# A change to a kernel

A Trainium2 kernel in Tile. Each change is traced through the code before it is run; then its result is given, and at the end why.

## The inputs

From the reference program:

~~~python
D_MODEL = 1024
BATCH = 1
SEQ = 1024
DEPTH = 1
N_Q_HEADS = 8
N_KV_HEADS = 2
HEAD_DIM = 64
WINDOW = 128
ATTN_BLOCK = WINDOW
ROPE_THETA = 10000.0
MLSTM_HEADS = 4
MLSTM_HEAD_DIM = 128
MLSTM_CHUNK = 64
CONV_WIDTH = 4
D_FF = -(-8 * D_MODEL // (3 * 256)) * 256
NORM_EPS = 1e-6
ATTN_Q_WIDTH = N_Q_HEADS * HEAD_DIM
ATTN_KV_WIDTH = N_KV_HEADS * HEAD_DIM
MLSTM_WIDTH = MLSTM_HEADS * MLSTM_HEAD_DIM
IN_SPLIT_SIZES = (ATTN_Q_WIDTH, ATTN_KV_WIDTH, ATTN_KV_WIDTH,
                  MLSTM_WIDTH, MLSTM_WIDTH, MLSTM_WIDTH, MLSTM_WIDTH,
                  MLSTM_HEADS, MLSTM_HEADS, D_MODEL, D_MODEL)
IN_WIDTH = sum(IN_SPLIT_SIZES)
RET_HEADS = 8
DSA_HEADS = 8
RET_WIDTH = RET_HEADS * HEAD_DIM
DSA_WIDTH = DSA_HEADS * HEAD_DIM
MIX_WIDTH = RET_WIDTH + DSA_WIDTH
IDX_HEADS = 8
IDX_DIM = 64
TOPK_MAX = 256
RET_CHUNK = 128
Q_BLOCK = 128
D_FF_2 = 2816
CONV_WIDTH_2 = 3
EPS = 1e-6
_drawn_inputs = setup_inputs
def setup_inputs(seed=0):
    out = dict(first_inputs(seed))
    for name, value in second_inputs(seed + 1).items():
        if name != "x":
            out[name + "_2"] = value
    return out
def setup_inputs(seed=0):
    import zlib
    import numpy as np
    out = dict(_drawn_inputs(seed))
    spreads = {}
    factors = {'conv_b': 8.0,
     'attn_sinks': 7.722,
     'mix_norm_post_2': 4.027,
     'ffn_norm_pre_2': 3.753,
     'ffn_norm_post_2': 5.511,
     'conv_b_2': 7.57}
    for name, (base, spread) in spreads.items():
        noise = np.random.default_rng([zlib.crc32(name.encode()), seed]).standard_normal(out[name].shape)
        drawn = base * np.exp(spread * noise) if base else spread * noise
        out[name] = __import__('jax').numpy.asarray(drawn.astype(out[name].dtype))
    for name, factor in factors.items():
        out[name] = (out[name] * factor).astype(out[name].dtype)
    return out
~~~

## The kernel

This version passes the check below. Parts that the changes do not touch are left out, as marked.

~~~python
import itertools
import math
from contextlib import ExitStack
import numpy as np
import concourse.bass as bass
from concourse import mybir
F32 = mybir.dt.float32
F32R = mybir.dt.float32r
BF16 = mybir.dt.bfloat16
I32 = mybir.dt.int32
AF = mybir.ActivationFunctionType
ALU = mybir.AluOpType
AX = mybir.AxisListType
P = 128
S = 1024
D = 1024
NT = S // P
KT = D // P
NF = 22
EPS = 1e-6
HALF = 512
R_BADA, R_GPREM, R_GPOSTM, R_GPREF, R_GPOSTF = 0, 6, 7, 8, 9
R_MPRE2, R_MPOST2, R_FPRE2, R_FPOST2 = 10, 11, 12, 13
C_CONV2W, C_CONV2B = 0, 3 * 2 * NF
C_CONVW = C_CONV2B + 2 * NF
# ... lines 26 to 29 left out
NCOLS = C_BADA + 16
# ... lines 31 to 48 left out
class Steps:
    def __init__(self):
        self.now, self.due, self.quota = 0, {}, 0.0
    def at(self, lag, fn, early=False):
        self.due.setdefault((self.now + lag, early), []).append(fn)
    def run(self, early=False):
        for fn in self.due.pop((self.now, early), []):
            fn()
class Builder:
    def __init__(self, tc, I, out, dbg=None):
        self.tc, self.nc, self.I, self.out, self.dbg = tc, tc.nc, I, out, dbg or {}
    def pool(self, es, name, bufs=1, space=None):
        kw = dict(name=name, bufs=bufs, reuse_waits="tile")
        if space is not None:
            kw["space"] = space
        return es.enter_context(self.tc.tile_pool(**kw))
    def setup(self, es):
        nc = self.nc
        self.big = self.pool(es, "big", 3)
        self.wp = self.pool(es, "wp")
        self.cp = self.pool(es, "cp")
        self.rows = self.pool(es, "rows", 3)
        self.psp = es.enter_context(self.tc.tile_pool(name="psp", bufs=8, space=bass.MemoryType.PSUM))
        self.dram = es.enter_context(self.tc.tile_pool(name="dram", bufs=1, space=bass.MemoryType.DRAM))
        self.ident = self.cp.tile([P, P], F32, name="ident")
        nc.sync.dma_start(self.ident, self.I["ident"])
        self.cols = self.cp.tile([P, NCOLS], F32, name="cols")
# ... lines 76 to 84 left out
    def ps(self):
        return self.psp.tile([P, 512], F32, tag="pa", bufs=3, name="pa")
    def pd(self):
        return self.psp.tile([P, 512], F32, tag="pd", bufs=4, name="pd")
    def bigtile(self, shape, dt):
        return self.big.tile(shape, dt, tag="big", name="big")
    def mm3(self, ps, lh, ll, rh, rl, start, stop):
        mm = self.nc.tensor.matmul
        mm(ps, lh, rh, start=start, stop=False)
        mm(ps, lh, rl, start=False, stop=False)
        mm(ps, ll, rh, start=False, stop=stop)
    def row(self, src):
        t = self.rows.tile([P, D], F32, tag="row", name="row")
        self.nc.sync.dma_start(t, src.partition_broadcast(P))
        return t
    def rstd(self, pool, ssum, n, width, eps=EPS):
        nc = self.nc
        v = pool.tile([P, width], F32, tag="rs_v", bufs=8, name="rs_v")
        nc.vector.tensor_scalar(v, ssum, 1.0 / n, eps, op0=ALU.mult, op1=ALU.add)
        r = pool.tile([P, width], F32, tag="rs_r", bufs=8, name="rs_r")
        nc.gpsimd.tensor_tensor(out=r, in0=v, in1=self.mhalf[:, :width], op=ALU.pow)
        return r
    def transpose_split(self, x, tbl, big, kt0, nkt):
        nc = self.nc
        for g in range(0, nkt, 4):
            ps = self.ps()
            for k in range(4):
                nc.tensor.transpose(ps[:, k * P : (k + 1) * P], x[:, (g + k) * P : (g + k + 1) * P], self.ident)
            src = ps.rearrange("p (k t) -> p k t", k=4)
# ... lines 114 to 126 stand in the diff
            steps.at(math.ceil(lag), fn, early=lag != int(lag))
        def run(slots):
            for slot in slots:
                steps.run(early=True)
# ... lines 131 to 146 stand in the diff
                nc.vector.scalar_tensor_tensor(x, y, r, x, op0=ALU.mult, op1=ALU.add)
# ... lines 148 to 159 stand in the diff
            if tb % 4 == 0:
# ... lines 161 to 167 stand in the diff
            square(ps[:, :256], sss[:, tb, u : u + 1])
        def proj(u, tb):
            def slot():
                part(u, tb, self.tok_major(bigs, tb, *W["o", u], 256))
                if u == 3:
# ... lines 173 to 249 stand in the diff
                self.mm3(ps, hidden[f][:, 0, tok], hidden[f][:, 1, tok], w[0][:, cw], w[1][:, cw], n == 0, n == len(fs) - 1)
            a = acc[0][:, tb, c * 512 : (c + 1) * 512]
            if gs[0] == 0:
                nc.vector.tensor_copy(a, ps)
            else:
                nc.vector.tensor_add(a, a, ps)
# ... lines 256 to 286 stand in the diff
                nc.sync.dma_start(xs[:, tb, :], x_mid[tb * P : (tb + 1) * P, :])
            halves = [slice(c * 512, (c + 1) * 512) for c in range(2)]
            ready = []
            def store(tb, y, r, parts):
                x = xs[:, tb, :]
# ... lines 292 to 322 stand in the diff
            if c:
                end(tb)
        def second(tb):
            both(g[1:], tb)
            end(tb)
        n = 4
        slots = [lambda tb=tb: both(g[:1], tb) for tb in range(n, NT)]
        slots += [lambda tb=tb, c=c: merged(tb, c) for tb in range(n) for c in range(2)]
        lead = [lambda tb=tb: fn(tb, self.tok_major(nxt, tb, *W[unit], 256)) for tb in range(NT)]
        k = len(slots)
        slots += [lambda tb=tb: second(tb) for tb in range(n, NT)]
        for i in range(3):
            slots.insert(k + 2 + 2 * i, lead[i])
        slots += lead[3:]
        at = {0: lambda: fetch("dn", G - 1, (1, 2, 2, 3)),
              5: lambda: fetch(*unit, (k - 5, k - 5, k - 4, k - 4), lo_engine=lambda i: nc.vector if i % 2 else nc.gpsimd),
# ... lines 339 to 344 stand in the diff
        tile = lambda: self.rows.tile([P, D], F32, tag="row", name="row")
        g = (R_GPOSTM, None, R_GPREF, R_GPOSTF)[j]
        c0 = D * (2 + j)
        acc = tile()
        nc.gpsimd.memset(acc, 0.0)
        nc.sync.dma_start(acc[0:1, :], self.I["b_ada"][:, c0 : c0 + D])
        raws = []
        for k in range(KT + 1):
            if k < KT:
                raws.append(tile())
                nc.sync.dma_start(raws[k], self.I["w_ada"][k * P : (k + 1) * P, c0 : c0 + D])
            if k:
                nc.vector.scalar_tensor_tensor(acc, raws[k - 1], self.ccol[:, k - 1 : k], acc, op0=ALU.mult, op1=ALU.add)
                yield
        if g is not None:
            gv = tile()
            nc.sync.dma_start(gv[0:1, :], self.I["rowvecs"][g : g + 1, :])
        for c in range(2):
            cs = slice(c * 512, (c + 1) * 512)
            ps = self.pd()
            nc.tensor.matmul(ps, self.ones, acc[:, cs], start=True, stop=True)
            if g is None:
                nc.vector.tensor_copy(acc[0:1, cs], ps[0:1, :])
            else:
                nc.vector.scalar_tensor_tensor(acc[0:1, cs], ps[0:1, :], 1.0 if j == 2 else 0.0, gv[0:1, cs], op0=ALU.add, op1=ALU.mult)
            yield
        nc.sync.dma_start(self.modrow[j : j + 1, :], acc[0:1, :])
    def first_unit(self, steps, pool, gp):
        nc, I = self.nc, self.I
        xs = self.bigtile([P, NT, D], F32)
        xt = self.bigtile([P, KT, S], F32)
        ss = pool.tile([P, NT], F32, name="n1_ss")
# ... lines 377 to 380 left out
        for tb in range(NT):
# ... lines 382 to 401 left out
        for _ in range(4):
            load()
        def stat(tb):
            junk = pool.tile([P, D], BF16, tag="junk", bufs=1, name="junk")
# ... lines 406 to 409 left out
        def scale(tb):
            nc.vector.tensor_scalar(xs[:, tb, :], xs[:, tb, :], ss[:, tb : tb + 1], None, op0=ALU.mult)
        def turn(tb):
            for g in range(2):
# ... lines 414 to 417 left out
                dst, src = xt[:, g * 4 : g * 4 + 4, tb * P : (tb + 1) * P], ps.rearrange("p (k t) -> p k t", k=4)
# ... lines 419 to 426 left out
        for _ in range(4):
            steps.run(early=True)
            steps.now += 1
        bigs = [self.bigtile([P, 2, KT, HALF], F32R) for _ in range(2)]
        sums = self.ps().rearrange("p (s i j n) -> p s i j n", s=4, i=2, j=2)
        pss = [self.pd() if tb < 4 else self.psp.tile([P, 512], F32, tag="py", bufs=1, name="py") if tb == 4 else self.ps() for tb in range(NT - 1)]
# ... lines 433 to 460 left out
        def product(tb, k, ps):
            h, c, tok = tb // 4, slice(k * 264, (k + 1) * 264), slice(tb % 4 * P, (tb % 4 + 1) * P)
            self.mm3(ps[:, :264], bigs[h][:, 0, k, tok], bigs[h][:, 1, k, tok], w[0][:, c], w[1][:, c], k == 0, k == KT - 1)
# ... lines 464 to 481 left out
        def last():
            ps = self.ps()
            for k in range(KT):
                product(NT - 1, k, ps)
            return ps
        return bigs, pss, last, w2
    def tok_major(self, bigs, tb, wh, wl, n):
        big, tok = bigs[tb // 4], slice(tb % 4 * P, (tb % 4 + 1) * P)
        ps = self.pd()
# ... lines 491 to 494 left out
    def weights_later(self, steps, src, lags, n=2048, lo_engine=None, dst=None, hi_engine=None):
        nc = self.nc
        raw = self.wp.tile([P, n], F32, tag="raw", bufs=1, name="raw")
# ... lines 498 to 511 left out
        for i, lag in enumerate(lags):
# ... lines 513 to 515 left out
        return self.mx.tile([P, 256], F32, tag="t1k", bufs=self.rings[0], name=name)
    def t2k(self, name, dt=F32):
        return self.mx.tile([P, 512], dt, tag="t2k", bufs=self.rings[1], name=name)
# ... lines 519 to 541 left out
        for h, dst in enumerate(dsts):
# ... lines 543 to 546 left out
        st = self.t2k("qs", F32R)
# ... lines 548 to 552 left out
    def stack_heads(self, st, dst, dve=False):
        nc = self.nc
        ps = self.ps()
# ... lines 556 to 577 left out
        for scale in (4096.0, 1.0):
# ... lines 579 to 585 left out
        cs = self.rows.tile([P, 2, NT, 64], F32, tag="row", name="cs1")
# ... lines 587 to 625 left out
            def turn():
                it["qt"] = self.t2k("qt", F32R)
                self.stack_heads(it["q"], it["qt"])
# ... lines 629 to 651 left out
            def scale():
                den = it["den"]
                nc.vector.reciprocal(den, den)
                for a in range(2):
                    s = it["s"][a][:, : 2 * n].rearrange("p (j t) -> p j t", j=2)
                    nc.gpsimd.tensor_tensor(out=s, in0=s, in1=den[:, 2 * a : 2 * a + 2, None].to_broadcast([P, 2, n]), op=ALU.mult)
# ... lines 658 to 676 left out
            def finish():
                yt = self.t1k("yt")
                nc.scalar.activation(yt, it["y"][:, :256], AF.Copy)
                nc.sync.dma_start(self.ya[:, 2 * g : 2 * g + 2, tb * P : (tb + 1) * P], yt.rearrange("p (j t) -> p j t", j=2))
# ... lines 681 to 691 left out
        rows = self.bigtile([P, 8, S], F32)
        ig, f, e, b, m, t5 = (rows[0:H, i, :] for i in range(6))
        for kind, dst in enumerate((ig, f)):
# ... lines 695 to 702 left out
        nc.scalar.activation(e, e, AF.Exp, scale=-1.0)
# ... lines 704 to 709 left out
        nc.scalar.activation(e, e, AF.Ln, bias=1.0)
# ... lines 711 to 758 left out
        ps = self.ps()
# ... lines 760 to 772 left out
            raw = self.mx.tile([P, 3 + HALF], F32, tag="craw", bufs=2, name="craw")
# ... lines 774 to 786 left out
        st = {"qk": qk, "tho": tho}
# ... lines 788 to 900 left out
        self.nc.scalar.activation(tg, ps, AF.Tanh, scale=0.5)
# ... lines 902 to 904 left out
        raw = self.rows.tile([P, S], F32, tag="row", name="yraw")
# ... lines 906 to 911 left out
        def fetch(j, h):
            f, tok = 2 * u + j, slice(h * HALF, (h + 1) * HALF)
            ts[j, h] = []
            for b in range(2):
                tg = self.mx.tile([P, HALF], F32, tag=f"mtg{b}", bufs=3 - b, name="mtg")
                nc.sync.dma_start(tg, (self.tga, self.tgm)[b][:, f, tok])
                ts[j, h].append(tg)
# ... lines 919 to 945 left out
        steps = Steps()
        seq = [("qa", 0), ("qa", 1)]
# ... lines 948 to 951 left out
        def tick(body, pace=1.0):
# ... lines 953 to 990 left out
                                def body():
                                    ps = self.pd()
                                    tok = slice(h * HALF, (h + 1) * HALF)
                                    for k in range(4):
                                        c = slice(b * 1024 + k * 256 + j * P, b * 1024 + k * 256 + (j + 1) * P)
                                        self.mm3(ps, w[0][:, c], w[1][:, c], ys[b][:, 0, k, tok], ys[b][:, 1, k, tok], k == 0, k == 3)
                                    part(j, h, b, ps)
# ... lines 998 to 1032 left out
                                def body():
                                    for k in range(4 * half, 4 * half + 4):
                                        c = slice(k * 256 + j * P, k * 256 + (j + 1) * P)
                                        self.mm3(ps, w[0][:, c], w[1][:, c], bigs[h][:, 0, k, :], bigs[h][:, 1, k, :], k == 0, k == KT - 1)
                                    if half:
                                        fn(j, h, ps)
# ... lines 1039 to 1053 left out
        nc, I = self.nc, self.I
# ... lines 1055 to 1075 left out
        nc, I = self.nc, self.I
# ... lines 1077 to 1105 left out
                rl = self.rows.tile([P, S], F32, tag="row", name="rl")
# ... lines 1107 to 1135 left out
        for i, tb in enumerate(tbs):
# ... lines 1137 to 1160 left out
        order = [i for i in reversed(range(n))]
# ... lines 1162 to 1174 left out
        lo, hi, up = (tile(k, I32) for k in ("lo", "hi", "up"))
        lo, hi, ua = lo[:, a0:], hi[:, a0:], up[:, a0:]
        nc.vector.tensor_scalar(lo, ta, 0xFFFF, None, op0=ALU.bitwise_and)
        nc.vector.tensor_scalar(lo, lo, 1.0, None, op0=ALU.add)
        nc.vector.tensor_scalar(hi, ta, 16, 0xFFFF, op0=ALU.logical_shift_right, op1=ALU.bitwise_and)
        nc.vector.tensor_scalar(ua, lo, 16, None, op0=ALU.logical_shift_right)
        nc.vector.tensor_tensor(out=hi, in0=hi, in1=ua, op=ALU.add)
        nc.vector.tensor_scalar(lo, lo, 0xFFFF, None, op0=ALU.bitwise_and)
        nc.vector.scalar_tensor_tensor(ua, hi, 16, lo, op0=ALU.logical_shift_left, op1=ALU.bitwise_or)
# ... lines 1184 to 1196 left out
        for i, tb in reversed(list(enumerate(tbs))):
# ... lines 1198 to 1200 left out
            eq = self.rows.tile([P, S], F32, tag="row", name="tk_eq")
            cum = self.rows.tile([P, S], F32, tag="row", name="tk_cum")
# ... lines 1203 to 1224 left out
        def turn(v, dst, tb):
            ps = self.ps()
            for j in range(2):
                nc.tensor.transpose(ps[:, j * P : (j + 1) * P], v[:, j * P : (j + 1) * P], self.ident)
            nc.scalar.activation(dst[:, :, tb * P : (tb + 1) * P], ps[:, :256].rearrange("p (j t) -> p j t", j=2), AF.Copy)
# ... lines 1230 to 1295 left out
        def finish(tb, o):
            ps = self.ps()
            for j in range(2):
                nc.tensor.transpose(ps[:, j * P : (j + 1) * P], o[:, j * P : (j + 1) * P], self.ident)
            yt = self.t1k("ryt")
            nc.scalar.activation(yt, ps[:, :256], AF.Copy)
            nc.sync.dma_start(self.ret[:, 2 * g : 2 * g + 2, tb * P : (tb + 1) * P], yt.rearrange("p (j t) -> p j t", j=2))
# ... lines 1303 to 1308 left out
    def sparse_load(self, steps, k, qts, lags, dve=False):
# ... lines 1310 to 1312 left out
            def fetch():
                q.append(self.rows.tile([P, 512], F32, tag="row", name="daq"))
                self.nc.sync.dma_start(q[0], self.aq[tb * P : (tb + 1) * P, :])
# ... lines 1316 to 1321 left out
        for i, tb in enumerate((NT - 1 - k, k)):
# ... lines 1323 to 1352 left out
        def scale(s, den):
            nc.vector.reciprocal(den, den)
            o = 0
            for i, tb in enumerate(tbs):
                n = (tb + 1) * P
                nc.gpsimd.tensor_tensor(out=s[:, o : o + n], in0=s[:, o : o + n], in1=den[:, i : i + 1].to_broadcast([P, n]), op=ALU.mult)
                o += n
# ... lines 1360 to 1374 left out
                    pos[tb] = self.psp.tile([P, 512], F32, tag="py", bufs=1, name="py") if tb == tbs[0] else self.pd()
# ... lines 1376 to 1385 left out
        def finish(tb):
            src = pos[tb].rearrange("p (k t) -> p k t", k=4)
            tok = slice(tb % 4 * P, (tb % 4 + 1) * P)
            hi = out[tb // 4][:, 0, 4:8, tok]
            nc.scalar.activation(hi, src, AF.Copy)
            nc.vector.tensor_sub(out[tb // 4][:, 1, 4:8, tok], src, hi.bitcast(F32))
        return head
    def block2_mixer(self, bigs, w):
# ... lines 1394 to 1396 left out
        with ExitStack() as es:
# ... lines 1398 to 1421 left out
            units = [("kx", 0), ("iq", 0), ("iq", 1), ("aq", 1)] + [(n, g) for g in range(2) for n in ("rq", "rk", "rv", "rg")]
            ret = None
            quota = 0
            for i, (name, g) in enumerate(units):
                tbs = range(2 if name == "iq" else 0, NT)
                m = len(tbs)
                if name == "kx":
                    fn = self.index_unit(steps, kit)
                elif name == "iq":
                    fn = self.index_scores(steps, g, kit, qring, isc)
                elif name == "aq":
                    fn = self.sparse_queries(g)
                else:
                    if name == "rq":
                        ret = self.retention_units(steps, g)
                    fn = ret[name]
                nxt = units[i + 1] if i + 1 < len(units) else ("wout2", 0)
# ... lines 1439 to 1461 left out
            def ret_part(i, eng):
                h, kt = divmod(i, 4)
                raw = self.rows.tile([P, HALF], F32, tag="row", name="rraw")
                nc.sync.dma_start(raw, self.ret[:, kt, h * HALF : (h + 1) * HALF])
                hi = out[h][:, 0, kt, :]
                nc.scalar.activation(hi, raw, AF.Copy)
                eng.tensor_tensor(out=out[h][:, 1, kt, :], in0=raw, in1=hi.bitcast(F32), op=ALU.subtract)
            for k in range(NT // 2):
                head = self.sparse_pair(steps, k, qts, sring, pring, isc, out)
                for h in range(8):
                    if h == 0 and k < NT // 2 - 1:
                        nxt = load(k + 1, ((0, 1, 3, 5, 7), (3, 4, 6, 8, 10)))
# ... lines 1474 to 1477 left out
                    steps.run()
                    if k and h in (0, 7):
                        ret_part(2 * k - 2 + h // 7, nc.gpsimd)
                    steps.now += 1
                qts = nxt
            for i in (6, 7):
                ret_part(i, nc.vector)
            held = {}
            while steps.due:
                steps.run(early=True)
                if len(held) < 3:
                    held[len(held)] = self.tok_major(out, len(held), *w, 256)
                steps.run()
                steps.now += 1
        return out, held, (w, w2)
    def run(self):
        I = self.I
        vec = lambda i: self.row(I["rowvecs"][i : i + 1, :])
        mod = lambda i: self.row(self.modrow[i : i + 1, :])
        with ExitStack() as es:
            self.setup(es)
            x1 = self.dram.tile([S, D], F32, name="x1_d")
            x2 = self.dram.tile([S, D], F32, name="x2_d")
            x3 = self.dram.tile([S, D], F32, name="x3_d")
            self.aq = self.dram.tile([S, 512], F32, name="aq_d")
# ... lines 1503 to 1523 stand in the diff
    w = w[:, cols]
    return np.ascontiguousarray(w.reshape(-1, P, w.shape[1]).transpose(1, 0, 2)).reshape(P, -1)
# ... lines 1526 to 1532 stand in the diff
    t, n = {}, 0
    for name, count in (("qa", 2), ("pair0", 4), ("pair1", 4), ("ga", 4), ("gm", 4), ("br", 4), ("wout", 4), ("gu", NF),
                        ("dn", NF // 2), ("kx", 1), ("iq", 2), ("aq", 2), ("rq", 2), ("rk", 2), ("rv", 2), ("rg", 2),
                        ("wout2", 4), ("gu2", NF), ("dn2", NF // 2)):
        t[name] = n
        n += count
    return t
UNITS = _unit_table()
def host_arrays(inp):
    a = {k: np.asarray(v) for k, v in inp.items()}
    f = np.float32
    groups = []
    def add(name, units):
        assert UNITS[name] == sum(len(g) for g in groups)
        groups.append(units)
    w = a["w_in"][0]
    add("qa", _pairs(w[:, 0:512], 2))
    for p in range(2):
        add(f"pair{p}", [_unit(w, slice(768 + j * 512 + p * 256, 768 + j * 512 + (p + 1) * 256)) for j in range(4)])
    add("ga", _pairs(w[:, 2824:3848], 4))
    add("gm", _pairs(w[:, 3848:4872], 4))
    wa, wm = a["w_branch_attn"][0], a["w_branch_mlstm"][0]
    add("br", [np.concatenate([x, y], 1) for x, y in zip(_pairs(wa, 4), _pairs(wm, 4))])
    add("wout", _pairs(a["w_out"][0], 4))
    add("gu", _gate_up(a["w_ffn_gate"][0], a["w_ffn_up"][0]))
    add("dn", _down(a["w_ffn_down"][0]))
# ... lines 1559 to 1623 left out
~~~

## The check

Each version is built for the chip and then run in the instruction-level simulator with its race detector on. The run must end, and the outputs must be finite and agree with the reference within bounds. A version can fail by a data race, a semaphore race, a deadlock, NaN or inf, wrong values, a read of memory that it has not written, or a refusal by the build. The simulator fills memory that was never written with NaN and refuses most reads of bytes that still belong to an earlier tile. Tile gives a tile its slot at its first write; tiles of one tag take their slots in the order in which the code first writes them, while other ready work may be reordered; a deadlock over slots is found when the kernel is built.

## Change 1, to the kernel above

~~~diff
--- before.py
+++ after.py
@@ -114,13 +114,19 @@
             hi, lo = (big[:, i, kt0 + g : kt0 + g + 4, tbl * P : (tbl + 1) * P] for i in range(2))
             nc.scalar.activation(hi, src, AF.Copy)
             nc.vector.tensor_sub(lo, src, hi.bitcast(F32))
-    def dense(self, pool, bigs, held, w0, names, x_src, x_mid, x_dst, rows, rows2, conv, ahead=None):
+    def dense(self, name, bigs, held, w0, names, x_src, x_mid, x_dst, rows, rows2, conv, ahead=None):
         nc = self.nc
         steps = Steps()
         W = {("o", i): w for i, w in enumerate(w0)}
         src = lambda kind, i: self.I["wu"][UNITS[names.get(kind, kind)] + i]
         grow, arow, shift = rows
-        mid, nxt = [], []
+        nxt = []
+        esx, eso = ExitStack(), ExitStack()
+        px = self.pool(esx, name + "x")
+        ring = 4 if conv else 6
+        raws = [px.tile([P, 2 + S], F32, name=f"craw{j}") for j in range(2)] if conv else None
+        h_d = self.dram.tile([NF, P, S], F32, name=name + "_h")
+        t_d = self.dram.tile([3, P, D], F32, name=name + "_t")
         def fetch(kind, i, lags, **kw):
             W[kind, i] = self.weights_later(steps, src(kind, i), lags, **kw)
         def after(lag, fn):
@@ -131,16 +137,22 @@
                 slot()
                 steps.run()
                 steps.now += 1
+        pools = {"c": px, "o": self.pool(eso, name + "o")}
         def load(tb, x):
-            xin = pool.tile([P, D], F32, tag="xin", bufs=2 if conv else 3, name="xin")
+            xin = pools["o"].tile([P, D], F32, tag="xin", bufs=2, name="xin")
             nc.sync.dma_start(xin, x[tb * P : (tb + 1) * P, :])
             return xin
+        def temp(nm="wt"):
+            return px.tile([P, HALF], F32, tag="wt", bufs=ring, name=nm)
         def square(x, ss):
-            junk = pool.tile([P, D], BF16, tag="junk", bufs=1, name="junk")
+            if pools["c"] is px:
+                junk = px.tile([P, D], BF16, tag="wt", bufs=ring, name="junk")
+            else:
+                junk = pools["c"].tile([P, D], BF16, tag="junk", bufs=1, name="junk")
             nc.scalar.activation(junk[:, : x.shape[1]], x, AF.Square, accum_out=ss)
         def column(tag, width=1):
-            return pool.tile([P, width], F32, tag=tag, bufs=8, name=tag)
-        def residual(tb, y, r, xin, dst, row, shift, lags):
+            return pools["c"].tile([P, width], F32, tag=tag, bufs=8, name=tag)
+        def residual(tb, y, r, xin, dst, row, shift, lags, out=None, ready=None):
             ss = column("ss")
             def add():
                 x = xin()
@@ -148,12 +160,15 @@
                 nc.sync.dma_start(dst[tb * P : (tb + 1) * P, :], x)
                 if row is not None:
                     square(x, ss)
-                    after(lags[1], lambda: scale(x, self.rstd(pool, ss, D, 1)))
+                    after(lags[1], lambda: scale(x, self.rstd(pools["c"], ss, D, 1)))
             def scale(x, r2):
                 def apply():
-                    nc.vector.scalar_tensor_tensor(y, x, r2, row, op0=ALU.mult, op1=ALU.mult)
+                    o = x if out else y
+                    nc.vector.scalar_tensor_tensor(o, x, r2, row, op0=ALU.mult, op1=ALU.mult)
                     if shift is not None:
-                        nc.gpsimd.tensor_tensor(out=y, in0=y, in1=shift, op=ALU.add)
+                        (nc.vector if out else nc.gpsimd).tensor_tensor(out=o, in0=o, in1=shift, op=ALU.add)
+                    if out:
+                        out[tb] = o
                 after(lags[2], apply)
             after(lags[0], add)
         def turn(x, tb, dst):
@@ -161,7 +176,8 @@
                 dst.append(self.bigtile([P, 2, KT, HALF], F32R))
             self.transpose_split(x[:, tb, :], tb % 4, dst[-1], 0, KT)
         mix = self.bigtile([P, NT, D], F32)
-        sss = pool.tile([P, NT, 4], F32, name="mss")
+        sss = px.tile([P, NT, 4], F32, name="mss")
+        yrow = {tb: mix[:, tb, :] for tb in range(NT - 2)}
         def part(u, tb, ps):
             c = slice(u * 256, (u + 1) * 256)
             nc.vector.tensor_mul(mix[:, tb, c], ps[:, :256], grow[:, c])
@@ -173,77 +189,262 @@
                     xin = load(tb, x_src)
                     ss = column("ss")
                     nc.vector.reduce_sum(ss, sss[:, tb, :], axis=AX.X)
-                    residual(tb, mix[:, tb, :], self.rstd(pool, ss, D, 1), lambda: xin, x_mid, arow, shift, (1, 1, 0.5))
-                    if tb == 3:
-                        for i in range(4):
-                            after(2 * i + 0.5, lambda t=i: turn(mix, t, mid))
-                    if tb == 7:
-                        for i in range(4):
-                            after(2 * i + 0.5, lambda t=4 + i: turn(mix, t, mid))
+                    residual(tb, mix[:, tb, :], self.rstd(pools["c"], ss, D, 1), lambda: xin, x_mid, arow, shift, (1, 1, 0.5),
+                             out=yrow if tb >= NT - 2 else None)
             return slot
-        def hid_tile(shape):
-            return pool.tile(shape, F32R, tag="hid", bufs=4, name="hid")
+        X, xt = {}, {}
+        def combo(m):
+            if m not in X:
+                if m == 3:
+                    X[m] = px.tile([P, 2, 4, HALF], F32R, name="xq")
+                else:
+                    pair = {1: (1, 2), 2: (1, 2), 5: (5, 6), 6: (5, 6), 7: (7, 4), 4: (7, 4)}[m]
+                    t = self.bigtile([P, 2, 2, 4, HALF], F32R)
+                    for i, j in enumerate(pair):
+                        X[j] = t[:, i]
+            return X[m]
+        def block(m, p):
+            e, o = 2 * p, 2 * p + 1
+            tb, half = {1: (e, 0), 2: (e, 1), 3: (o, 1), 5: (e, 0), 6: (o, 1), 7: (o, 0), 4: (e, 1)}[m]
+            return yrow[tb][:, half * HALF : (half + 1) * HALF]
+        def turn_block(m, p):
+            dst = combo(m)
+            s = xt[p][:, (m == 4) * HALF : (m == 4) * HALF + HALF] if m in (7, 4) and p in xt else block(m, p)
+            ps = self.ps()
+            for k in range(4):
+                nc.tensor.transpose(ps[:, k * P : (k + 1) * P], s[:, k * P : (k + 1) * P], self.ident)
+            v = ps.rearrange("p (k t) -> p k t", k=4)
+            hi, lo = (dst[:, i, :, p * P : (p + 1) * P] for i in range(2))
+            nc.scalar.activation(hi, v, AF.Copy)
+            nc.vector.tensor_sub(lo, v, hi.bitcast(F32))
+        def combine(p, eng):
+            e, o = yrow[2 * p], yrow[2 * p + 1]
+            e1, e2, o1, o2 = e[:, :HALF], e[:, HALF:], o[:, :HALF], o[:, HALF:]
+            for out, a, b in ((e1, o1, e1), (o1, o2, o1), (o2, o2, e1), (e2, e2, o2)):
+                eng.tensor_tensor(out=out, in0=a, in1=b, op=ALU.subtract)
+            if p < 3:
+                nc.sync.dma_start(t_d[p, :, :HALF], o1)
+                nc.sync.dma_start(t_d[p, :, HALF:], e2)
+        def back(p):
+            xt[p] = self.rows.tile([P, D], F32, tag="row", name="xt")
+            nc.sync.dma_start(xt[p], t_d[p])
+        tags = itertools.cycle(["wx", "whi", "wlo", "whi", "wlo"])
+        quarters = {"n": 0}
+        raw, sums, wq = {}, {}, {}
+        def raw_load(f):
+            raw[f] = self.wp.tile([P, 2048], F32, tag="raw", bufs=1, name="raw")
+            nc.sync.dma_start(raw[f], src("gu", f))
+        def prep(f, m, eng):
+            n = quarters["n"]
+            quarters["n"] += 1
+            if n % 2 == 0:
+                tag = next(tags)
+                pl, bufs = (px, 1) if tag == "wx" else (self.wp, 2)
+                quarters["t"] = pl.tile([P, 2, 2, HALF], F32R, tag=tag, bufs=bufs, name=tag)
+            w = wq[f, m] = quarters["t"][:, n % 2]
+            a11, a12, a21, a22 = (raw[f][:, i * HALF : (i + 1) * HALF] for i in range(4))
+            sub = lambda a, b, op=ALU.subtract: total(a, b, op)
+            def total(a, b, op):
+                t = px.tile([P, HALF], F32, tag="ws", bufs=3, name="ws")
+                nc.vector.tensor_tensor(out=t, in0=a, in1=b, op=op)
+                return t
+            if m in (6, 5, 3) and (f, 5) not in sums:
+                sums[f, 5] = sub(a21, a22, ALU.add)
+                sums[f, 6] = sub(sums[f, 5], a11)
+            if m == 3:
+                sums[f, 3] = sub(a12, sums[f, 6])
+            if m == 7:
+                sums[f, 7] = sub(a11, a21)
+            s = {1: a11, 2: a12, 4: a22}.get(m)
+            if s is None:
+                s = sums[f, m]
+            nc.scalar.activation(w[:, 0], s, AF.Copy)
+            eng.tensor_tensor(out=w[:, 1], in0=s, in1=w[:, 0].bitcast(F32), op=ALU.subtract)
+        banks, tt = {}, {}
+        even = lambda x: x.rearrange("p (b e t) -> p b e t", e=2, t=P)[:, :, 0]
+        odd = lambda x: x.rearrange("p (b e t) -> p b e t", e=2, t=P)[:, :, 1]
+        four = lambda x: x.rearrange("p (b t) -> p b t", t=P)
+        def multiply(f, m, c=slice(0, HALF)):
+            b = {1: "A", 2: "A", 6: "B", 7: "B", 4: "B", 5: "Z", 3: "Z"}[m]
+            first = (f, b) not in banks
+            if first:
+                banks[f, b] = self.ps() if b == "B" else self.pd()
+            ps, w, x = banks[f, b], wq[f, m], X[m]
+            for k in range(4):
+                lh, ll = w[:, 0, k * P : (k + 1) * P], w[:, 1, k * P : (k + 1) * P]
+                for i, (l, r) in enumerate(((lh, x[:, 0, k, c]), (lh, x[:, 1, k, c]), (ll, x[:, 0, k, c]))):
+                    nc.tensor.matmul(ps[:, c], l, r, start=first and k == 0 and i == 0, stop=k == 3 and i == 2, skip_group_check=True)
+        def plus(out, a, b, op=ALU.add):
+            nc.vector.tensor_tensor(out=out, in0=a, in1=b, op=op)
+        def after_product(f, m, special=False, c=slice(0, HALF)):
+            A, B, Z = (banks.get((f, k)) for k in "ABZ")
+            t = tt.setdefault(f, {})
+            if m == 1:
+                if "t1" not in t:
+                    t["t1"] = temp()
+                nc.scalar.activation(t["t1"][:, c], A[:, c], AF.Copy)
+            elif m == 3 and special:
+                if "p3" not in t:
+                    t["p3"] = temp()
+                nc.scalar.activation(t["p3"][:, c], Z[:, c], AF.Copy)
+            elif m == 6:
+                t["u2"] = temp()
+                plus(t["u2"], t["t1"], B)
+                if special:
+                    c12(f)
+            elif m == 7:
+                t["w"] = temp()
+                plus(t["w"], t["t1"], B)
+                if special:
+                    plus(t["w"], t["w"], t["p3"], ALU.subtract)
+                if conv:
+                    plus(odd(raws[1][:, 2:]), four(t["w"]), four(Z))
+                else:
+                    plus(t["w"], t["w"], Z)
+                    if special:
+                        product(f, 1)
+            elif m == 2:
+                if conv:
+                    nc.scalar.activation(even(raws[0][:, 2:]), four(A), AF.Copy)
+                else:
+                    t["sg"] = temp()
+                    nc.scalar.activation(t["sg"], A, AF.Silu)
+            elif m == 3:
+                c12(f)
+                if not conv:
+                    product(f, 1)
+            elif m == 4:
+                if conv:
+                    plus(even(raws[1][:, 2:]), four(t["t1"]), four(B))
+                else:
+                    plus(t["t1"], t["t1"], B)
+                    product(f, 0)
+        def c12(f):
+            t, Z = tt[f], banks[f, "Z"]
+            if conv:
+                plus(odd(raws[0][:, 2:]), four(t["u2"]), four(Z))
+            else:
+                plus(t["u2"], t["u2"], Z)
+                nc.scalar.activation(t["u2"], t["u2"], AF.Silu)
+        def product(f, o):
+            t = tt[f]
+            h, u = (t["u2"], t["w"]) if o else (t["sg"], t["t1"])
+            (nc.gpsimd if o else nc.vector).tensor_tensor(out=h, in0=h, in1=u, op=ALU.mult)
+            nc.sync.dma_start(h_d[f, :, o * HALF : (o + 1) * HALF], h)
+        def conv_start(f, j):
+            col = j * NF + f
+            cv = tt[f]["cv", j] = pools["v"].tile([P, S], F32, tag=f"cv{j}", bufs=1, name="cv")
+            nc.scalar.activation(cv, raws[j][:, 2:], AF.Identity, scale=self.cols[:, C_CONV2W + 4 * NF + col : C_CONV2W + 4 * NF + col + 1],
+                                 bias=self.cols[:, C_CONV2B + col : C_CONV2B + col + 1])
+        def conv_taps(f, j):
+            col = j * NF + f
+            cv = tt[f]["cv", j]
+            for i in (1, 0):
+                wc = self.cols[:, C_CONV2W + i * 2 * NF + col : C_CONV2W + i * 2 * NF + col + 1]
+                nc.vector.scalar_tensor_tensor(cv, raws[j][:, i : i + S], wc, cv, op0=ALU.mult, op1=ALU.add)
+            if j == 0:
+                nc.scalar.activation(cv, cv, AF.Silu)
+        def conv_end(f):
+            g, u = tt[f]["cv", 0], tt[f]["cv", 1]
+            nc.vector.tensor_tensor(out=g, in0=g, in1=u, op=ALU.mult)
+            nc.sync.dma_start(h_d[f], g)
         for tb, ps in held.items():
             part(0, tb, ps)
         first = [tb for tb in (5, 6, 7, 0, 1, 2, 3, 4) if tb not in held] if held else list(range(NT))
         slots = [(0, tb) for tb in first] + [(1, tb) for tb in range(NT)]
         slots += [(2, 0), (2, 1), (3, 0), (3, 1)] + [(u, tb) for tb in range(2, NT) for u in (2, 3)]
-        calls = {(1, 0): lambda: fetch("o", 2, (1, 2, 3, 4)), (1, 5): lambda: fetch("o", 3, (3, 3, 4, 4)),
-                 (3, 1): lambda: fetch("gu", 0, (4, 5, 6, 7), dst=hid_tile), (2, 6): lambda: fetch("gu", 1, (4, 5, 6, 7))}
+        calls = {(1, 0): [lambda: fetch("o", 2, (1, 2, 3, 4))], (1, 5): [lambda: fetch("o", 3, (3, 3, 4, 4))]}
         if ("o", 1) not in W:
-            calls[0, 0] = lambda: fetch("o", 1, range(4, 8))
-        run([(lambda s=s: (calls.get(s, int)(), proj(*s)())) for s in slots])
-        hidden, acc = {}, []
-        rows2 = rows2()
-        raws = [pool.tile([P, 2 + HALF], F32, name=f"craw{j}") for j in range(2)] if conv else None
-        def gate_up(f):
-            w = W["gu", f]
-            pss, cs, ends = {}, {}, {}
-            def convolve(h, j, ps):
-                col = j * NF + f
-                wc = [self.cols[:, C_CONV2W + i * 2 * NF + col : C_CONV2W + i * 2 * NF + col + 1] for i in range(3)]
-                bc = self.cols[:, C_CONV2B + col : C_CONV2B + col + 1]
-                raw = raws[j]
-                if h == 0:
-                    nc.gpsimd.memset(raw[:, 0:2], 0.0)
-                else:
-                    nc.gpsimd.tensor_copy(raw[:, 0:2], ends[j])
-                nc.scalar.activation(raw[:, 2:], ps, AF.Copy)
-                if h == 0:
-                    ends[j] = pool.tile([P, 2], F32, tag=f"end{j}", bufs=2, name="cend")
-                    nc.gpsimd.tensor_copy(ends[j], raw[:, HALF : HALF + 2])
-                cv = cs[j] = pool.tile([P, HALF], F32, tag=f"cv{j}", bufs=1, name="cv")
-                nc.scalar.activation(cv, ps, AF.Identity, scale=wc[2], bias=bc)
-                nc.vector.scalar_tensor_tensor(cv, raw[:, 1 : 1 + HALF], wc[1], cv, op0=ALU.mult, op1=ALU.add)
-                nc.vector.scalar_tensor_tensor(cv, raw[:, 0:HALF], wc[0], cv, op0=ALU.mult, op1=ALU.add)
-            def product(h):
-                if f not in hidden:
-                    hidden[f] = hid_tile([P, 2, S])
-                hi, lo = (hidden[f][:, i, h * HALF : (h + 1) * HALF] for i in range(2))
-                g, u = (cs[0], cs[1]) if conv else (pss[0], pss[1])
-                sg = pool.tile([P, HALF], F32, tag="sg", bufs=1 if conv else 2, name="sg")
-                nc.scalar.activation(sg, g, AF.Silu)
-                nc.vector.tensor_mul(sg, sg, u)
-                nc.scalar.activation(hi, sg, AF.Copy)
-                nc.gpsimd.tensor_tensor(out=lo, in0=sg, in1=hi.bitcast(F32), op=ALU.subtract)
-            def slot(h, j, half):
-                if half == 0:
-                    pss[j] = self.pd()
-                for k in range(4 * half, 4 * half + 4):
-                    c = slice(k * 256 + j * P, k * 256 + (j + 1) * P)
-                    self.mm3(pss[j], w[0][:, c], w[1][:, c], mid[h][:, 0, k, :], mid[h][:, 1, k, :], k == 0, k == KT - 1)
-                if half:
-                    if conv:
-                        convolve(h, j, pss[j])
-                    if j:
-                        product(h)
-            return [lambda h=h, j=j, half=half: slot(h, j, half) for h in range(2) for j in range(2) for half in range(2)]
+            calls[0, 0] = [lambda: fetch("o", 1, range(4, 8))]
+        d = lambda m, p: lambda: turn_block(m, p)
+        q = lambda f, m, eng=nc.gpsimd: lambda: prep(f, m, eng)
+        if conv:
+            calls[2, 2] = [lambda: [nc.gpsimd.memset(r[:, 0:2], 0.0) for r in raws]]
+        calls[2, 4] = [lambda: raw_load(0), d(3, 0), d(1, 0)]
+        calls[3, 4] = [d(2, 0)]
+        calls[2, 5] = [lambda: combine(0, nc.gpsimd)]
+        calls[3, 5] = [d(3, 1), d(1, 1)]
+        calls[2, 6] = [d(2, 1), q(0, 1)]
+        calls[3, 6] = [lambda: combine(1, nc.gpsimd), q(0, 3)]
+        calls[3, 7] = [d(3, 2), d(1, 2)]
+        run([(lambda s=s: ([fn() for fn in calls.get(s, ())], proj(*s)())) for s in slots])
+        lo, hi = slice(0, 256), slice(256, HALF)
+        post = []
+        def slot(f, m, pre=(), c=slice(0, HALF), special=False):
+            def body():
+                for fn in post:
+                    fn()
+                post.clear()
+                for fn in pre:
+                    fn()
+                multiply(f, m, c)
+                post.append(lambda: after_product(f, m, special, c))
+            return body
+        v = nc.vector
+        run([
+            slot(0, 1, [d(2, 2), lambda: combine(2, nc.gpsimd), q(0, 2)], lo, True),
+            slot(0, 3, [d(5, 0), d(6, 0), q(0, 5)], lo, True),
+            slot(0, 2, [d(5, 1), d(6, 1), q(0, 6)], lo, True),
+            slot(0, 1, [d(5, 2), d(6, 2), d(1, 3), d(3, 3), d(2, 3), lambda: [back(p) for p in range(3)], lambda: combine(3, v), q(0, 7)], hi, True),
+            slot(0, 3, [d(7, 0), d(4, 0), q(0, 4)], hi, True),
+            slot(0, 2, [d(7, 1), d(4, 1)], hi, True),
+            slot(0, 5, [d(5, 3), d(6, 3), lambda: raw_load(1)], special=True),
+            slot(0, 6, [d(7, 2), d(4, 2), q(1, 1)], special=True),
+            slot(0, 7, [d(7, 3), d(4, 3), q(1, 6)], special=True),
+            slot(0, 4, [q(1, 5), q(1, 7)], special=True),
+        ])
+        eso.close()
+        if conv:
+            pools["v"] = self.pool(eso, name + "v")
+        order = (1, 6, 5, 7, 2, 3, 4)
+        groups, hidden = {}, {}
+        def hid_piece(f, c, hraw, eng):
+            hi, lo = (hidden[f][:, i, c * HALF : (c + 1) * HALF] for i in range(2))
+            s = hraw[:, c * HALF : (c + 1) * HALF]
+            nc.scalar.activation(hi, s, AF.Copy)
+            eng.tensor_tensor(out=lo, in0=s, in1=hi.bitcast(F32), op=ALU.subtract)
+        def first_hidden():
+            t = self.bigtile([P, 4, 2, S], F32R)
+            for i in range(4):
+                hidden[i] = t[:, i]
+        def early_hid(f):
+            hr = self.rows.tile([P, S], F32, tag="row", name="hraw")
+            nc.sync.dma_start(hr, h_d[f])
+            groups[f] = hr
+        for f in range(1, NF):
+            pre = [[] for _ in range(7)]
+            if conv:
+                g = f - 1
+                pre[0] += [lambda g=g: conv_start(g, 0)]
+                pre[1] += [lambda g=g: conv_taps(g, 0), lambda g=g: conv_start(g, 1)]
+                pre[2] += [lambda g=g: conv_taps(g, 1)]
+                pre[3] += [lambda g=g: conv_end(g)]
+            if f == 1:
+                pre[0] += [q(1, 2), q(1, 3)]
+                pre[1] += [q(1, 4)]
+            else:
+                pre[0] += [q(f, 3, v if conv else nc.gpsimd), q(f, 4)]
+            if f + 1 < NF:
+                pre[1] += [lambda f=f: raw_load(f + 1)]
+                for i in range(5):
+                    pre[2 + i] += [q(f + 1, order[i], v if conv and i in (2, 4) else nc.gpsimd)]
+            else:
+                pre[1] += [lambda: [early_hid(i) for i in range(3)]]
+                pre[2] += [lambda: fetch("dn", 0, (1, 2, 3, 4), lo_engine=lambda i: v if i % 2 else nc.gpsimd)]
+                pre[3] += [first_hidden, lambda: hid_piece(0, 0, groups[0], v)]
+                pre[4] += [lambda: hid_piece(0, 1, groups[0], nc.gpsimd), lambda: hid_piece(1, 0, groups[1], v)]
+                pre[5] += [lambda: hid_piece(1, 1, groups[1], nc.gpsimd)]
+                pre[6] += [lambda: early_hid(3)]
+            run([slot(f, m, pre[i]) for i, m in enumerate(order)])
+        f = NF - 1
+        acc = []
+        tokens = (lambda tb: slice(tb * P, (tb + 1) * P)) if conv else (lambda tb: slice(tb % 2 * HALF + tb // 2 * P, tb % 2 * HALF + tb // 2 * P + P))
         def down(gs, tb, c):
             if not acc:
                 acc.append(self.bigtile([P, NT, D], F32))
             ps = self.pd()
             fs = [2 * g + i for g in gs for i in range(2)]
-            tok = slice(tb * P, (tb + 1) * P)
+            tok = tokens(tb)
             for n, f in enumerate(fs):
                 w = W["dn", f // 2]
                 cw = slice(f % 2 * D + c * 512, f % 2 * D + (c + 1) * 512)
@@ -256,31 +457,56 @@
         def both(gs, tb):
             for c in range(2):
                 down(gs, tb, c)
+        def tail(i):
+            for fn in post:
+                fn()
+            post.clear()
+            if conv:
+                if i == 0:
+                    conv_start(f, 0)
+                    conv_taps(f, 0)
+                    conv_start(f, 1)
+                elif i == 1:
+                    conv_taps(f, 1)
+                    conv_end(f)
+                    eso.close()
+            if i == 1:
+                esx.close()
+                self.end_pool = pools["c"] = pools["o"] = self.pool(eso, name + "d")
+        def hid_load(g):
+            t = pools["o"].tile([P, 2, 2, S], F32R, tag="hid", bufs=2, name="hid")
+            for i in range(2):
+                hidden[2 * g + i] = t[:, i]
+                hr = pools["o"].tile([P, S], F32, tag="hraw", bufs=2, name="hraw")
+                nc.sync.dma_start(hr, h_d[2 * g + i])
+                groups[2 * g + i] = hr
+        def hid_later(g, lags):
+            steps.at(lags[0], lambda: hid_load(g), early=True)
+            for i, lag in enumerate(lags[1:]):
+                f = 2 * g + i // 2
+                steps.at(lag, lambda f=f, i=i: hid_piece(f, i % 2, groups[f], v if i % 2 else nc.gpsimd), early=True)
+        G = NF // 2
+        g = (G - 2, G - 1)
+        rows2v = []
+        for n in range(G - 2):
+            fetch("dn", n + 1, range(4, 8))
+            if n == 0:
+                for i in range(4):
+                    steps.at(1 + i, lambda i=i: hid_piece(2 + i // 2, i % 2, groups[2 + i // 2], v if i % 2 else nc.gpsimd), early=True)
+                steps.at(7, lambda: rows2v.extend(rows2()), early=True)
+            else:
+                hid_later(n + 1, (0, 1, 2, 3, 4))
+            run([(lambda n=n, tb=tb: (tail(tb) if n == 0 and tb < 2 else None, both((n,), tb))) for tb in range(NT)])
+        hid_later(g[1], (0, 1, 1, 2, 3))
         def finish(tb, xin, row):
             a = acc[0][:, tb, :]
             ss = column("ss")
             square(a, ss)
             def scale():
-                r = self.rstd(pool, ss, D, 1)
-                nc.gpsimd.tensor_tensor(out=a, in0=a, in1=rows2[0], op=ALU.mult)
+                r = self.rstd(pools["c"], ss, D, 1)
+                nc.gpsimd.tensor_tensor(out=a, in0=a, in1=rows2v[0], op=ALU.mult)
                 residual(tb, a, r, xin, x_dst, row, None, (1, 1, 1))
             after(1, scale)
-        a, b = gate_up(0), gate_up(1)
-        run(a[:4] + b[:4] + a[4:])
-        fetch("gu", 2, range(4))
-        run(b[4:])
-        seq, ready = [], 2
-        G = NF // 2
-        for n in range(G - 2):
-            f = min(NF, 2 * n + 3)
-            seq += [("gu", i) for i in range(ready, f)] + [("dn", n)]
-            ready = f
-        seq += [("gu", f) for f in range(ready, NF)]
-        g = (G - 2, G - 1)
-        for i, (kind, n) in enumerate(seq):
-            slots = gate_up(n) if kind == "gu" else [lambda tb=tb: both((n,), tb) for tb in range(NT)]
-            fetch(*(seq + [("dn", g[0])])[i + 1], range(4, 8))
-            run(slots)
         if ahead is None:
             xs = self.bigtile([P, NT, D], F32)
             for tb in range(NT):
@@ -292,31 +518,32 @@
                 for h in parts:
                     nc.vector.scalar_tensor_tensor(x[:, h], y[:, h], r, x[:, h], op0=ALU.mult, op1=ALU.add)
                     nc.sync.dma_start(x_dst[tb * P : (tb + 1) * P, h], x[:, h])
-            def slot(tb, c):
+            def last(tb, c):
                 h = halves[c]
                 if c == 0:
-                    ready.append((column("ss2", 2), pool.tile([P, D], F32, tag="xin", bufs=2, name="yout")))
+                    ready.append((column("ss2", 2), pools["o"].tile([P, D], F32, tag="xin", bufs=2, name="yout")))
                 ss, y = ready[tb]
                 down(g[1:] if tb < 4 else g, tb, c)
                 a = acc[0][:, tb, h]
                 square(a, ss[:, c : c + 1])
-                (nc.vector if c else nc.gpsimd).tensor_tensor(out=y[:, h], in0=a, in1=rows2[0][:, h], op=ALU.mult)
+                (nc.vector if c else nc.gpsimd).tensor_tensor(out=y[:, h], in0=a, in1=rows2v[0][:, h], op=ALU.mult)
                 if c:
                     st = column("ss")
                     nc.vector.tensor_add(st, ss[:, 0:1], ss[:, 1:2])
-                    r = self.rstd(pool, st, D, 1)
+                    r = self.rstd(pools["c"], st, D, 1)
                     if tb < NT - 1:
                         after(1, lambda: store(tb, y, r, [slice(0, D)]))
                     else:
                         store(tb, y, r, halves)
             fetch("dn", g[1], (2, 2, 3, 3))
-            run([lambda tb=tb: both(g[:1], tb) for tb in range(4)] + [lambda tb=tb, c=c: slot(tb, c) for tb in range(NT) for c in range(2)])
+            run([lambda tb=tb: both(g[:1], tb) for tb in range(4)] + [lambda tb=tb, c=c: last(tb, c) for tb in range(NT) for c in range(2)])
+            eso.close()
             return None, None
         (unit, then), fn = ahead
         def end(tb):
             xin = []
             steps.at(1, lambda: xin.append(load(tb, x_mid)), early=True)
-            finish(tb, lambda: xin[0], rows2[1])
+            finish(tb, lambda: xin[0], rows2v[1])
             after(5.5, lambda: turn(acc[0], tb, nxt))
         def merged(tb, c):
             down(g, tb, c)
@@ -339,6 +566,7 @@
               k + 4: lambda: fetch(*then, range(4, 8))}
         run([(lambda i=i, s=s: (at.get(i, int)(), s())) for i, s in enumerate(slots)])
         assert not steps.due
+        eso.close()
         return nxt, W[then]
     def ada_rest(self, j):
         nc = self.nc
@@ -1503,21 +1731,19 @@
             ET = mybir.EngineType
             es.enter_context(self.tc.manual_schedule(engines={ET.PE, ET.DVE, ET.Activation, ET.Pool}))
             bigs, w0 = self.block1_mixer()
-            with ExitStack() as es2:
-                pool = self.pool(es2, "of1")
+            if True:
                 def queries(tb, ps):
                     if tb == 0:
-                        self.mx, self.rings = pool, (5, 0)
+                        self.mx, self.rings = self.end_pool, (5, 0)
                         cs = self.rows.tile([P, 2, NT, 64], F32, tag="row", name="cs2")
                         self.nc.sync.dma_start(cs, I["cossin2"])
                         self.cos, self.sin = cs[:, 0], cs[:, 1]
                     self.sparse_queries(0)(tb, ps)
-                bigs, w0 = self.dense(pool, bigs, {}, w0, {"o": "wout", "gu": "gu", "dn": "dn"}, I["x"], x1, x2, (mod(0), mod(2), mod(1)),
+                bigs, w0 = self.dense("of1", bigs, {}, w0, {"o": "wout", "gu": "gu", "dn": "dn"}, I["x"], x1, x2, (mod(0), mod(2), mod(1)),
                                       lambda: (mod(3), vec(R_MPRE2)), False, ((("aq", 0), ("kx", 0)), queries))
             bigs, held, w0 = self.block2_mixer(bigs, w0)
-            with ExitStack() as es2:
-                pool = self.pool(es2, "of2")
-                self.dense(pool, bigs, held, w0, {"o": "wout2", "gu": "gu2", "dn": "dn2"}, x2, x3, self.out,
+            if True:
+                self.dense("of2", bigs, held, w0, {"o": "wout2", "gu": "gu2", "dn": "dn2"}, x2, x3, self.out,
                            (vec(R_MPOST2), vec(R_FPRE2), None), lambda: (vec(R_FPOST2), None), True)
 INV_FREQ = (np.float64(10000.0) ** (-np.arange(32) / 32.0)).astype(np.float32)
 def _unit(w, cols):
@@ -1526,7 +1752,11 @@
 def _pairs(w, n, width=256):
     return [_unit(w, slice(i * width, (i + 1) * width)) for i in range(n)]
 def _gate_up(g, u):
-    return [_unit(np.concatenate([g[:, i * P : (i + 1) * P], u[:, i * P : (i + 1) * P]], 1), slice(None)) for i in range(NF)]
+    units = []
+    for i in range(NF):
+        c = slice(i * P, (i + 1) * P)
+        units.append(np.concatenate([_unit(x[h * HALF : (h + 1) * HALF], c) for x in (g, u) for h in range(2)], 1))
+    return units
 def _down(w):
     return [_unit(w[i * 256 : (i + 1) * 256], slice(None)) for i in range(NF // 2)]
 def _unit_table():
~~~

### Trace

1. The hunks in order.
   - `dense` takes a name and opens pools `px` and `name+"o"`, adds DRAM `h_d` and `t_d`, and has `raws` of [P, 2+1024].
   - `load`, `temp`, `square` and `column` move to these pools; `residual` can leave its result in the `xin` tile.
   - `sss` moves to `px`, and `yrow` names rows of `mix`.
   - New helpers: `combo`, `turn_block`, `combine`, `back`, `raw_load`, `prep`, `multiply`, `after_product`, `c12`, `product` and the convolution steps. They use tags `wx`, `whi`, `wlo`, `ws`, `wt`, `row`, `big`, and PSUM banks A and Z (`pd`) and B (`ps`).
   - A special first unit f=0 in ten slots, six of them half width; then f=1..21 with seven slots each.
   - The `down` phase reads hidden back from `h_d`, with pools swapped in `tail`.
   - `run` drops the outer pools. `_gate_up` packs four [1024/2, 128] blocks per unit.

2. Packing. `_unit(x[h*512:(h+1)*512], c)` gives [128, 4·128] = 512 columns, and four of them give 2048. `prep` slices `raw[f]` into a11, a12 (gate, two K halves) and a21, a22 (up). This matches `n=2048`.

3. Is the seven-product algebra right? `combine` leaves e1=o1−e1 (T1), o1=o2−o1 (T3), o2=o2−T1 (T2), e2=e2−T2 (−T4). Weights are S1=a21+a22, S2=S1−a11, S4=a12−S2, S3=a11−a21. In order 1,6,5,7,2,3,4: u2=M1+M6; w=M1+M6+M7+M5, the odd up output; A=M1+M2, the even gate; u2+Z with Z=M5+M3, the odd gate; t1+B with the negated M4, the even up output. In the special order Z holds M3 first, so `w` subtracts `p3` before adding Z. All four outputs agree.

4. `big` has three slots: `bigs[0]`, `bigs[1]` and `mix`. `combo(1)` is first written at (2,4), after the last `bigs[0]` read at (3,3). `combo(5)` comes at special slot 0, after (3,7) ended `bigs[1]`. `combo(7)` is written at special slot 4, after the last `mix` read, `d(6,2)` in slot 3; blocks 0..2 then come from `xt`. No slot waits on a later reader.

5. Is `yrow[7]` set before use? (3,7) runs at time i. `add` comes at i+1, `scale` at i+2, `apply` early at i+3. `d(3,3)` is in special slot 3, time i+4. The entry exists. `d(3,0)` at (2,4) is five slots after (3,1), also late enough.

6. `row` ring of 3: `grow`, `arow`, `shift` end by time i+3. `back` makes three `xt` at i+4. `early_hid` takes three after those are turned, and the fourth comes at `pre[6]`, after both pieces of hidden 0. Closed.

7. `raw` has one buffer. `raw_load(1)` is in special slot 6, after `q(0,4)` in slot 4; `raw_load(2)` is listed behind `q(1,4)`. `ws` holds 3: for f=0 sums 5, 6, 3 fill it, and sum 7 in slot 3 takes sum 3's slot after `q(0,3)` at (3,6) read it. In steady order 5, 6, 7, then 3: sum 3 takes sum 5's slot after `q(f,5)`. These rings turn without a cycle.

8. Matmul flags with half widths. `first = (f, b) not in banks`, so for A only the first matmul of slot 0 has `start`, over columns 0:256. The Trainium skill's PSUM page says that such a start clears the written bits over the whole 2 KiB bank and not its data. The later `hi` product of m=1 has no start, finds clear bits and overwrites. So hi gets correct values once slot 3 has run; before that those columns hold whatever the previous owner left.

9. Who reads A in between? The special run is
   - slot 0: m=1, `lo`
   - slot 1: m=3, `lo`
   - slot 2: m=2, `lo`
   - slot 3: m=1, `hi`
   - slot 4: m=3, `hi`
   - slot 5: m=2, `hi`.

   Each body first runs `post`, then `pre`, then `multiply`. So the drain of slot 2 is issued at the start of slot 3, before `multiply(0, 1, hi)`.

10. Does the drain respect `c`? For m=1: `activation(t["t1"][:, c], A[:, c], AF.Copy)`; for m=3: `t["p3"][:, c], Z[:, c]`. For m=2 the lines are `t["sg"] = temp()` and `nc.scalar.activation(t["sg"], A, AF.Silu)`, with neither `c` nor `special`. The convolution branch is `activation(even(raws[0][:, 2:]), four(A), AF.Copy)`, where `four(A)` is [P, 4, 128], again all 512 columns.

11. Columns 256:512 of A at that point: the tile comes from `self.pd()` inside slot 0's `multiply`. Its writes so far are m=1 `lo` and m=2 `lo`, both `ps[:, 0:256]`. `banks` has one entry per (f, b), so no other tile stands in, and nothing memsets A. Nothing has written hi under this tile. The `pd` tag has four buffers, used by every `tok_major` before this, so those bytes belong to an earlier tile or were never written. The read covers 256 fp32 columns on all 128 partitions.

12. Could dependency tracking delay that read until hi is written? The writer, slot 3's `multiply`, is traced after the reader; it would be ordered after the read, as a write after a read. Could it be harmless to the values? After slot 5 a new `sg` tile replaces the first with full data, or `raws[0]` is overwritten, so outputs would be right. The read itself still takes place, and the check refuses it.

13. Remaining places, briefly. `product(f, 1)` multiplies on GpSimd, with both operands in SBUF `wt` tiles, so no PSUM operand goes to that engine. `plus` on VectorE has at most one PSUM input each time (`t1` with B, `w` with Z). At `first_hidden`, in slot 3 of f=21, the (5,6) X tile has had its last products in slots 1 and 2, so a `big` slot can come free. Pool sizes cannot be totalled from the printed lines.

14. Forecast: the products, rings and turn order hold by the lines traced. The m=2 drain after the first half-width product reads the upper half of bank A before anything has written it, on every schedule and already in the first `dense` call. The run is expected to stop there with a read of unwritten or foreign bytes.

Verdict before the run: it reads memory that it has not written, or goes out of bounds (chance of passing: 7 in 100).

### Result

The version deadlocked.

~~~text
DeadlockException: Deadlock detected!
Tile raw_12966 (needed by I-12967, InstDMACopy from kernel.py::726) is waiting for a slot of tag 'raw' (without tag= or offset=, a tile's tag is its name) of pool 'wp' (bufs=1); all of that tag's slots are held by raw_12575.
Tile xin_12481 (needed by I-12482, InstDMACopy from kernel.py::143) is waiting for a slot of tag 'xin' (without tag= or offset=, a tile's tag is its name) of pool 'of1d' (bufs=2); all of that tag's slots are held by xin_12400, xin_12449.
If the tiles on a line above must be live at the same time, raise bufs= for their tag or give some of them another tag.
  line 1850, in kernel: with tile.TileContext(nc) as tc:
~~~

## Why change 1 failed

Another version passed the same check. Against the failing version (the hunks that bear on the fault; 3 others are left out):

~~~diff
--- before.py
+++ after.py
@@ -139,7 +139,7 @@
                 steps.now += 1
         pools = {"c": px, "o": self.pool(eso, name + "o")}
         def load(tb, x):
-            xin = pools["o"].tile([P, D], F32, tag="xin", bufs=2, name="xin")
+            xin = pools["o"].tile([P, D], F32, tag="xin", bufs=2 if conv or pools["c"] is px else 3, name="xin")
             nc.sync.dma_start(xin, x[tb * P : (tb + 1) * P, :])
             return xin
         def temp(nm="wt"):
@@ -304,12 +299,14 @@
                     if special:
                         product(f, 1)
             elif m == 2:
+                if special and c.start == 0:
+                    return
                 if conv:
                     nc.scalar.activation(even(raws[0][:, 2:]), four(A), AF.Copy)
                 else:
                     t["sg"] = temp()
                     nc.scalar.activation(t["sg"], A, AF.Silu)
-            elif m == 3:
+            elif m == 3 and not special:
                 c12(f)
                 if not conv:
                     product(f, 1)
@@ -473,18 +470,18 @@
             if i == 1:
                 esx.close()
                 self.end_pool = pools["c"] = pools["o"] = self.pool(eso, name + "d")
-        def hid_load(g):
-            t = pools["o"].tile([P, 2, 2, S], F32R, tag="hid", bufs=2, name="hid")
+        def hid_load(f):
+            if f % 2 == 0:
+                t = pools["o"].tile([P, 2, 2, S], F32R, tag="hid", bufs=2, name="hid")
+                hidden[f], hidden[f + 1] = t[:, 0], t[:, 1]
+            groups[f] = pools["o"].tile([P, S], F32, tag="hraw", bufs=2 if conv else 1, name="hraw")
+            nc.sync.dma_start(groups[f], h_d[f])
+        def hid_later(g, lags):
             for i in range(2):
-                hidden[2 * g + i] = t[:, i]
-                hr = pools["o"].tile([P, S], F32, tag="hraw", bufs=2, name="hraw")
-                nc.sync.dma_start(hr, h_d[2 * g + i])
-                groups[2 * g + i] = hr
-        def hid_later(g, lags):
-            steps.at(lags[0], lambda: hid_load(g), early=True)
-            for i, lag in enumerate(lags[1:]):
-                f = 2 * g + i // 2
-                steps.at(lag, lambda f=f, i=i: hid_piece(f, i % 2, groups[f], v if i % 2 else nc.gpsimd), early=True)
+                f = 2 * g + i
+                steps.at(lags[3 * i], lambda f=f: hid_load(f), early=True)
+                for c in range(2):
+                    steps.at(lags[3 * i + 1 + c], lambda f=f, c=c: hid_piece(f, c, groups[f], v if c else nc.gpsimd), early=True)
         G = NF // 2
         g = (G - 2, G - 1)
         rows2v = []
~~~

In the last phase of the first `dense` call, `load` allocates `xin` with `bufs=2`; the passing kernel had `bufs=2 if conv else 3`. `end(tb)` in slot s loads at s+1 (early). `add` follows at s+2, and `apply`, the last reader of `x`, at s+4.

`k` is 12, and the two lists with the inserted `lead` entries put `end` in slots 5, 7, 9, 11, 12, 13, 15, 17. Slots 11, 12, 13 are consecutive (tb 3, 4, 5). The `add` of tb 5 and the `apply` of tb 3 both fall at 15. In the list for 14, `finish`'s `scale` for tb 5 was appended inside slot 13, ahead of `residual`'s `scale` for tb 3, appended by the `steps.run()` after it. So `add`(5) precedes `apply`(3) on VectorE, whose order `manual_schedule` fixes.

`add`(5) needs a third `xin`; tb 3 and 4 hold both, and tb 3 is freed only by `apply`(3) behind it. These are likely xin_12481, xin_12400 and xin_12449. The `raw` line is likely a consequence: conversions of raw_12575 queue behind the stuck engine.

The repair's `3` in that phase cures it. Its single non-`conv` `hraw` buffer gives back 4096 bytes per partition, exactly one `xin`.

The trace in hindsight. No step visited the changed ring. Step 1 says only that `load` moves to another pool, yet the diff prints `bufs=2 if conv else 3` becoming `bufs=2`. Steps 6 and 7 counted `row`, `raw` and `ws` but never `xin`, and step 13 did not return to it. Running `end`, `finish` and `residual` over slots 11 to 13 would have shown three `xin` needed before the first is released.

The partial read in steps 10 to 12 matches the printed code: the m=2 drain takes all of `A` after only its lower half was written. It stands in the failing version, but no program was built, so it is not run. Step 14's forecast that the run stops at that read is wrong, since the build ends first. Step 4 also misplaces `combo(5)`: by the numbering of step 9, `d(5, 0)` stands in special slot 1, not 0, which leaves that step's conclusion as it was. The passing version does not have it: `if special and c.start == 0: return`.

To carry over. When a change lowers `bufs` for a tag, list each tile's first write and last reader through the delayed steps, including their order within one step. On an engine whose order is fixed, a new tile's use placed before the last read that frees its slot deadlocks.
